# Tail of the expert phase: loading and use of the final norm gain, split of the final squares, and interleaving of the second-to-last pair's scatter with the last pair's hidden products

A Trainium2 kernel in raw Bass, reviewed for correctness before it was run.

## The reference

~~~python
import math
import jax, jax.numpy as jnp
from jax import lax
import numpy as np
D_MODEL = 2048
BATCH = 1
SEQ = 256
DEPTH = 1
M_HEADS = 4
M_HEAD_DIM = 256
M_WIDTH = M_HEADS * M_HEAD_DIM
M_CHUNK = 64
M_CONV = 4
A_HEADS = 8
A_HEAD_DIM = 128
A_WIDTH = A_HEADS * A_HEAD_DIM
MOBA_BLOCK = 256
MOBA_TOPK = 3
Q_CHUNK = 16
REL_BUCKETS = 32
REL_MAX_DIST = 128
N_GROUPS = 4
EXP_PER_GROUP = 8
N_EXPERTS = N_GROUPS * EXP_PER_GROUP
TOP_K_IN_GROUP = 2
D_FF_EXPERT = 256
N_BRANCH = 2
RMS_EPS = 1e-6
LN_EPS = 1e-5
IN_COLS = 4 * M_WIDTH + 2 * M_HEADS + 3 * A_WIDTH + N_BRANCH * D_MODEL
kernel_name = 'hybrid_mlstm_moba_hmoe'
def _split_cols(z):
    sizes = (M_WIDTH,) * 4 + (M_HEADS,) * 2 + (A_WIDTH,) * 3 + (D_MODEL,) * N_BRANCH
    idx, acc = [], 0
    for s in sizes[:-1]:
        acc += s
        idx.append(acc)
    return jnp.split(z, idx, axis=-1)
def rms_norm(x, g):
    xf = x.astype(jnp.float32)
    y = xf * lax.rsqrt(jnp.mean(xf * xf, axis=-1, keepdims=True) + RMS_EPS)
    return (y * g.astype(jnp.float32)).astype(x.dtype)
def causal_dwconv(x, w):
    c = x.shape[-1]
    return lax.conv_general_dilated(x, w[:, None, :], window_strides=(1,),
                                    padding=[(M_CONV - 1, 0)],
                                    dimension_numbers=('NWC', 'WIO', 'NWC'),
                                    feature_group_count=c)
def rel_bucket(n):
    n = jnp.maximum(n, 0)
    max_exact = REL_BUCKETS // 2
    nf = jnp.maximum(n, 1).astype(jnp.float32)
    large = max_exact + (jnp.log(nf / max_exact) / math.log(REL_MAX_DIST / max_exact)
                         * (REL_BUCKETS - max_exact)).astype(jnp.int32)
    large = jnp.minimum(large, REL_BUCKETS - 1)
    return jnp.where(n < max_exact, n, large)
def mlstm_chunkwise(q, k, v, ig, fg):
    B, S, H, dh = q.shape
    nc = S // M_CHUNK
    L = M_CHUNK
    def to_chunks(t):
        t = t.astype(jnp.float32).reshape((B, nc, L) + t.shape[2:])
        return jnp.moveaxis(jnp.moveaxis(t, 3, 2), 1, 0)
    qs = to_chunks(q)
    ks = to_chunks(k * (dh ** -0.5))
    vs = to_chunks(v)
    is_ = to_chunks(ig)
    fs = to_chunks(jax.nn.log_sigmoid(fg.astype(jnp.float32)))
    causal = jnp.tril(jnp.ones((L, L), dtype=bool))
    def step(carry, xs):
        C, n, m = carry
        qc, kc, vc, ic, fc = xs
        b = jnp.cumsum(fc, axis=-1)
        dlog = b[..., :, None] - b[..., None, :] + ic[..., None, :]
        dlog = jnp.where(causal, dlog, -jnp.inf)
        inter = b + m[..., None]
        mt = jnp.maximum(inter, jnp.max(dlog, axis=-1))
        dmat = jnp.exp(dlog - mt[..., None])
        wi = jnp.exp(inter - mt)
        s = jnp.einsum('bhtd,bhsd->bhts', qc, kc) * dmat
        num = (jnp.einsum('bhts,bhse->bhte', s, vc)
               + wi[..., None] * jnp.einsum('bhtd,bhde->bhte', qc, C))
        den = jnp.sum(s, axis=-1) + wi * jnp.einsum('bhtd,bhd->bht', qc, n)
        h = num / jnp.maximum(jnp.abs(den), jnp.exp(-mt))[..., None]
        bl = b[..., -1]
        endlog = bl[..., None] - b + ic
        m_new = jnp.maximum(bl + m, jnp.max(endlog, axis=-1))
        ws = jnp.exp(endlog - m_new[..., None])
        decay = jnp.exp(bl + m - m_new)
        wk = ws[..., None] * kc
        C = decay[..., None, None] * C + jnp.einsum('bhsd,bhse->bhde', wk, vc)
        n = decay[..., None] * n + jnp.sum(wk, axis=2)
        return (C, n, m_new), h
    init = (jnp.zeros((B, H, dh, dh), jnp.float32),
            jnp.zeros((B, H, dh), jnp.float32),
            jnp.zeros((B, H), jnp.float32))
    _, hs = lax.scan(step, init, (qs, ks, vs, is_, fs))
    h = jnp.moveaxis(jnp.moveaxis(hs, 0, 1), 2, 3)
    return h.reshape(B, S, H, dh)
def head_layernorm(h, g):
    mu = jnp.mean(h, axis=-1, keepdims=True)
    var = jnp.mean(jnp.square(h - mu), axis=-1, keepdims=True)
    y = (h - mu) * lax.rsqrt(var + LN_EPS)
    B, S, H, dh = h.shape
    return y.reshape(B, S, H * dh) * g.astype(jnp.float32)
def moba_attention(q, k, v, rel_bias):
    B, S, H, dh = q.shape
    f32 = jnp.float32
    nb = -(-S // MOBA_BLOCK)
    s_pad = nb * MOBA_BLOCK
    topk = min(MOBA_TOPK, nb)
    q = jnp.transpose(q, (0, 2, 1, 3)) * (dh ** -0.5)
    pad = ((0, 0), (0, 0), (0, s_pad - S), (0, 0))
    k = jnp.pad(jnp.transpose(k, (0, 2, 1, 3)), pad)
    v = jnp.pad(jnp.transpose(v, (0, 2, 1, 3)), pad)
    kblk = k.reshape(B, H, nb, MOBA_BLOCK, dh)
    vblk = v.reshape(B, H, nb, MOBA_BLOCK, dh)
    kmean = jnp.mean(kblk.astype(f32), axis=3)
    bidx = jnp.arange(B)[:, None, None, None]
    hidx = jnp.arange(H)[None, :, None, None]
    blk_off = jnp.arange(MOBA_BLOCK)
    nsel = topk * MOBA_BLOCK
    def chunk(ci):
        q0 = ci * Q_CHUNK
        qc = lax.dynamic_slice_in_dim(q, q0, Q_CHUNK, axis=2).astype(f32)
        qpos = q0 + jnp.arange(Q_CHUNK)
        own = q0 // MOBA_BLOCK
        gate = jnp.einsum('bhqd,bhnd->bhqn', qc, kmean)
        gate = jnp.where(jnp.arange(nb) < own, gate, -jnp.inf)
        _, idx = lax.top_k(gate, topk)
        valid = jnp.arange(topk) < own
        ksel = kblk[bidx, hidx, idx]
        vsel = vblk[bidx, hidx, idx]
        kpos = idx[..., None] * MOBA_BLOCK + blk_off
        bias_sel = rel_bias[rel_bucket(qpos[:, None, None] - kpos), hidx[..., None]]
        ls = jnp.einsum('bhqd,bhqkjd->bhqkj', qc, ksel.astype(f32)) + bias_sel
        ls = jnp.where(valid[:, None], ls, -jnp.inf)
        kown = lax.dynamic_slice_in_dim(k, own * MOBA_BLOCK, MOBA_BLOCK, axis=2)
        vown = lax.dynamic_slice_in_dim(v, own * MOBA_BLOCK, MOBA_BLOCK, axis=2)
        rel_own = qpos[:, None] - (own * MOBA_BLOCK + blk_off)[None, :]
        bias_own = jnp.transpose(rel_bias[rel_bucket(rel_own)], (2, 0, 1))
        lo = jnp.einsum('bhqd,bhjd->bhqj', qc, kown.astype(f32)) + bias_own
        lo = jnp.where(rel_own >= 0, lo, -jnp.inf)
        logits = jnp.concatenate([ls.reshape(B, H, Q_CHUNK, nsel), lo], axis=-1)
        p = jax.nn.softmax(logits.astype(f32), axis=-1)
        ps = p[..., :nsel].reshape(B, H, Q_CHUNK, topk, MOBA_BLOCK)
        po = p[..., nsel:]
        out = (jnp.einsum('bhqkj,bhqkjd->bhqd', ps, vsel.astype(f32))
               + jnp.einsum('bhqj,bhjd->bhqd', po, vown.astype(f32)))
        return out.astype(q.dtype)
    outs = lax.map(chunk, jnp.arange(S // Q_CHUNK))
    out = jnp.transpose(outs, (1, 2, 0, 3, 4)).reshape(B, H, S, dh)
    return jnp.transpose(out, (0, 2, 1, 3)).reshape(B, S, H * dh)
def hier_moe(h, w_grp, b_grp, w_exp, b_exp, w1, w3, w2):
    B, S, D = h.shape
    f32 = jnp.float32
    t = h.reshape(-1, D)
    pg = jax.nn.softmax((t @ w_grp).astype(f32) + b_grp.astype(f32), axis=-1)
    pg_top, g_sel = lax.top_k(pg, 1)
    el = ((t @ w_exp).astype(f32) + b_exp.astype(f32)).reshape(-1, N_GROUPS, EXP_PER_GROUP)
    el = jnp.take_along_axis(el, g_sel[:, :, None], axis=1)[:, 0]
    pe_top, e_sel = lax.top_k(jax.nn.softmax(el, axis=-1), TOP_K_IN_GROUP)
    w = pg_top * pe_top / jnp.sum(pe_top, axis=-1, keepdims=True)
    eid = g_sel * EXP_PER_GROUP + e_sel
    combine = jnp.sum(jax.nn.one_hot(eid, N_EXPERTS, dtype=f32) * w[..., None], axis=1)
    hid = jax.nn.silu(jnp.einsum('td,edf->tef', t, w1)) * jnp.einsum('td,edf->tef', t, w3)
    hid = hid * combine[..., None].astype(hid.dtype)
    out = jnp.einsum('tef,efd->td', hid, w2)
    return out.reshape(B, S, D).astype(h.dtype)
def hybrid_layer(x, norm1_g, w_in, conv_w, if_bias, mnorm_g, w_branch_m, w_branch_a,
                 w_out, rel_bias, norm2_g, w_grp, b_grp, w_exp, b_exp, w1, w3, w2):
    B, S, _ = x.shape
    h = rms_norm(x, norm1_g)
    z = h @ w_in
    qm, km, vm, om, im, fm, qa, ka, va, gm, ga = _split_cols(z)
    qk = jax.nn.silu(causal_dwconv(jnp.concatenate([qm, km], axis=-1), conv_w))
    qm, km = qk[..., :M_WIDTH], qk[..., M_WIDTH:]
    heads_m = lambda t: t.reshape(B, S, M_HEADS, M_HEAD_DIM)
    ig = im + if_bias[:M_HEADS]
    fg = fm + if_bias[M_HEADS:]
    hm = mlstm_chunkwise(heads_m(qm), heads_m(km), heads_m(vm), ig, fg)
    hm = (jax.nn.sigmoid(om.astype(jnp.float32)) * head_layernorm(hm, mnorm_g)).astype(x.dtype)
    heads_a = lambda t: t.reshape(B, S, A_HEADS, A_HEAD_DIM)
    ha = moba_attention(heads_a(qa), heads_a(ka), heads_a(va), rel_bias)
    y = jax.nn.sigmoid(gm) * (hm @ w_branch_m) + jax.nn.sigmoid(ga) * (ha @ w_branch_a)
    x = x + y @ w_out
    x = x + hier_moe(rms_norm(x, norm2_g), w_grp, b_grp, w_exp, b_exp, w1, w3, w2)
    return x
def setup_inputs(seed: int = 0) -> dict:
    key = jax.random.key(seed)
    ks = jax.random.split(key, 20)
    f32 = jnp.float32
    def nrm(k, shape, scale):
        return jax.random.normal(k, shape, f32) * scale
    i_bias = nrm(ks[4], (DEPTH, M_HEADS), 0.1)
    f_bias = jnp.linspace(3.0, 6.0, M_HEADS, dtype=f32)[None, :] + nrm(ks[5], (DEPTH, M_HEADS), 0.1)
    return {
        'x': nrm(ks[0], (BATCH, SEQ, D_MODEL), 1.0),
        'norm1_g': 1.0 + nrm(ks[1], (DEPTH, D_MODEL), 0.02),
        'w_in': nrm(ks[2], (DEPTH, D_MODEL, IN_COLS), D_MODEL ** -0.5),
        'conv_w': nrm(ks[3], (DEPTH, M_CONV, 2 * M_WIDTH), M_CONV ** -0.5),
        'if_bias': jnp.concatenate([i_bias, f_bias], axis=-1),
        'mnorm_g': 1.0 + nrm(ks[6], (DEPTH, M_WIDTH), 0.02),
        'w_branch_m': nrm(ks[7], (DEPTH, M_WIDTH, D_MODEL), M_WIDTH ** -0.5),
        'w_branch_a': nrm(ks[8], (DEPTH, A_WIDTH, D_MODEL), A_WIDTH ** -0.5),
        'w_out': nrm(ks[9], (DEPTH, D_MODEL, D_MODEL), D_MODEL ** -0.5),
        'rel_bias': nrm(ks[10], (REL_BUCKETS, A_HEADS), 0.5),
        'norm2_g': 1.0 + nrm(ks[11], (DEPTH, D_MODEL), 0.02),
        'w_grp': nrm(ks[12], (DEPTH, D_MODEL, N_GROUPS), D_MODEL ** -0.5),
        'b_grp': nrm(ks[13], (DEPTH, N_GROUPS), 0.01),
        'w_exp': nrm(ks[14], (DEPTH, D_MODEL, N_EXPERTS), D_MODEL ** -0.5),
        'b_exp': nrm(ks[15], (DEPTH, N_EXPERTS), 0.01),
        'w1': nrm(ks[16], (DEPTH, N_EXPERTS, D_MODEL, D_FF_EXPERT), D_MODEL ** -0.5),
        'w3': nrm(ks[17], (DEPTH, N_EXPERTS, D_MODEL, D_FF_EXPERT), D_MODEL ** -0.5),
        'w2': nrm(ks[18], (DEPTH, N_EXPERTS, D_FF_EXPERT, D_MODEL), D_FF_EXPERT ** -0.5),
        'final_g': 1.0 + nrm(ks[19], (D_MODEL,), 0.02),
    }
def reference(x, norm1_g, w_in, conv_w, if_bias, mnorm_g, w_branch_m, w_branch_a, w_out,
              rel_bias, norm2_g, w_grp, b_grp, w_exp, b_exp, w1, w3, w2, final_g):
    for l in range(DEPTH):
        x = hybrid_layer(x, norm1_g[l], w_in[l], conv_w[l], if_bias[l], mnorm_g[l],
                         w_branch_m[l], w_branch_a[l], w_out[l], rel_bias, norm2_g[l],
                         w_grp[l], b_grp[l], w_exp[l], b_exp[l], w1[l], w3[l], w2[l])
    return rms_norm(x, final_g)
_drawn_inputs = setup_inputs
def setup_inputs(seed=0):
    import zlib
    import numpy as np
    out = dict(_drawn_inputs(seed))
    spreads = {}
    factors = {'mnorm_g': 3.285, 'b_grp': 4.928, 'b_exp': 11.581, 'final_g': 8.509, 'norm2_g': 2.76}
    for name, (base, spread) in spreads.items():
        noise = np.random.default_rng([zlib.crc32(name.encode()), seed]).standard_normal(out[name].shape)
        drawn = base * np.exp(spread * noise) if base else spread * noise
        out[name] = __import__('jax').numpy.asarray(drawn.astype(out[name].dtype))
    for name, factor in factors.items():
        out[name] = (out[name] * factor).astype(out[name].dtype)
    return out
~~~

## The kernel before

This version passed the check below.

Parts that the change does not touch are left out, as marked.

~~~python
from contextlib import ExitStack, contextmanager
import numpy as np
import concourse.bass as bass
from concourse import mybir
F32 = mybir.dt.float32
F32R = mybir.dt.float32r
I32 = mybir.dt.int32
ALU = mybir.AluOpType
ACT = mybir.ActivationFunctionType
AX = mybir.AxisListType
ds = bass.ds
P = 128
T = 256
TT = T // P
D = 2048
DC = D // P
M_HEADS, M_DIM = 4, 256
M_WIDTH = M_HEADS * M_DIM
A_HEADS, A_DIM = 8, 128
A_WIDTH = A_HEADS * A_DIM
CONV = 4
BUCKETS, MAX_DIST = 32, 128
GROUPS, PER_GROUP = 4, 8
EXPERTS = GROUPS * PER_GROUP
FF = 256
FC = FF // P
RMS_EPS, LN_EPS = 1e-6, 1e-5
MASKED = -1e30
COL_QK, COL_V, COL_O = 0, 2 * M_WIDTH, 3 * M_WIDTH
COL_IF = 4 * M_WIDTH
COL_QA = COL_IF + 2 * M_HEADS
COL_KA, COL_VA = COL_QA + A_WIDTH, COL_QA + 2 * A_WIDTH
COL_GATES = COL_VA + A_WIDTH
UNIT = 256
HALF_K = DC // 2
RAW = 4
PAIR_HALVES = 4
WARM = 12
WARM_ROUTE, WARM_SELECT = 11, 10
EARLY = 12
HALF_LEAD, NO_LEAD = 5, 8
UNITS_QK = 2 * M_WIDTH // UNIT
UNITS_QKA = 2 * A_WIDTH // UNIT
UNITS_VO = 2 * M_WIDTH // UNIT
UNITS_VA = A_WIDTH // UNIT
UNITS_GATES = 2 * D // UNIT
UNITS_BRANCH = D // UNIT
UNITS_OUT = D // UNIT
UNIT_QKA = UNITS_QK
UNIT_VO = UNIT_QKA + UNITS_QKA
UNIT_VA = UNIT_VO + UNITS_VO
UNIT_GATES = UNIT_VA + UNITS_VA
UNIT_BRANCH = UNIT_GATES + UNITS_GATES
UNIT_OUT = UNIT_BRANCH + UNITS_BRANCH
UNITS = UNIT_OUT + UNITS_OUT
HALVES = 2 * UNITS
SLOTS = 64
PAIRS = 2 * T
CHUNKS = T // SLOTS
GROUPS_OUT = TT * D // 512
N_PAIRS = EXPERTS // 2
PARTS = 4
PART_K = DC // 2
REV = 384
G1_ROW, CONV_ROW, MN_ROW = 0, DC, DC + CONV * DC
G2_ROW = MN_ROW + M_WIDTH // P
PARAM_ROWS = G2_ROW + DC
# ... lines 68 to 98 left out
def layer(nc, x, norm1_g, w_in, conv_w, if_bias, mnorm_g, w_branch_m, w_branch_a, w_out, rel_bias,
          norm2_g, w_grp, b_grp, w_exp, b_exp, w1, w3, w2, final_g, onehot, out):
    ctx = ExitStack()
    with ctx:
# ... lines 103 to 110 left out
        def sem(name):
            return ctx.enter_context(nc.semaphore(name))
        KB = 1024
        AT_TOK = place["at"]
        AT_ACT = AT_TOK + 24 * KB
        AT_WRAW = AT_ACT + 32 * KB
        AT_WSPLIT = AT_WRAW + 32 * KB
        AT_GATES = AT_WSPLIT + 32 * KB
        AT_QK = AT_GATES + 32 * KB
        AT_SMALL = AT_QK + 32 * KB
# ... lines 121 to 137 left out
        fin = sb("fin", [P, TT, D], at=AT_TOK + 16 * KB)
        fin_g = sb("fin_g", [P, D], at=AT_TOK + 32 * KB)
        x2g = sb("x2g", [P, TT, D], at=AT_GATES)
        ident = sb("ident", [P, P])
# ... lines 142 to 150 left out
        AT_PHASE = place["at"]
# ... lines 152 to 163 left out
        AT_CONV = place["at"]
        bias_at = sb("bias_at", [P, A_HEADS, T])
        qk_now = sb("qk_now", [P, 8, T])
        AT_VA_NOW = place["at"]
# ... lines 168 to 171 left out
        AT_HM = place["at"]
        hm = sb("hm", [P, TT, M_DIM])
        aa_rows = [sb("aa_rows_01", [P, 2, T], at=AT_VA_NOW), sb("aa_rows_23", [P, 2, T], at=AT_HM)]
        AT_EARLY = AT_CONV + 20 * KB
# ... lines 176 to 202 left out
        AT_HID = place["at"]
# ... lines 204 to 216 left out
        AT_ONES_R = place["at"]
# ... lines 218 to 223 left out
        AT_SEL = place["at"]
        sel = sb("sel", [P, TT, PAIRS], F32R)
        rms_diag = sb("rms_diag", [P, TT, P])
        assert place["at"] <= AT_W2
        xe = [sb("xe_a", [P, DC, SLOTS], at=AT_QK), sb("xe_b", [P, DC, SLOTS], at=AT_QK + 4 * KB)]
        xe_first = sb("xe_first", [P, DC, SLOTS], at=AT_TOK + 52 * KB)
        ys_hi = sb("ys_hi", [P, D], F32R, at=AT_QK + 8 * KB)
# ... lines 231 to 244 left out
        ps = ctx.enter_context(nc.psum_tensor("ps", [P, 8, 512], F32))
        rev_dram = nc.dram_tensor("rev_dram", (A_HEADS, REV), F32, kind="Internal").ap()
        aa_dram = nc.dram_tensor("aa_dram", (M_HEADS, T), F32, kind="Internal").ap()
        max_dram = nc.dram_tensor("max_dram", (M_HEADS, T), F32, kind="Internal").ap()
# ... lines 249 to 263 left out
 sem(n) for n in ("if_products", "if_copied", "if_summed", "absf_ready", "expf_ready", "onef_ready", "lnf_ready",
# ... lines 265 to 298 left out
        rms_diag_ready, rms_summed, rank_read, x2_whole, x2_final, sel_first, w3_last = (sem(n) for n in (
            "rms_diag_ready", "rms_row_summed", "ranks_and_rms_row_read", "x2_whole", "x2_final", "first_choice_marked",
            "w3_last_quarter_loaded"))
        mix_ready, mix_turned, slots_ready, scattered, added, ys_rounded = (sem(n) for n in (
            "mix_ready", "mix_turned", "slots_ready", "scattered", "added", "ye_rounded"))
        fing_loaded, squares3, squares_total, out_stored, x2g_ready = (sem(n) for n in (
            "final_g_loaded", "squares3", "squares_total", "out_stored", "x2g_ready"))
        out_left = [sem("out_left_0"), sem("out_left_1")]
        out_right = [sem("out_right_0"), sem("out_right_1")]
        dve_x = sem("dve_expert_step")
        win_v = w_in.rearrange("(h k p) n -> p h k n", h=2, p=P)
        wout_v = w_out.rearrange("(h k p) n -> p h k n", h=2, p=P)
        wbm_v = w_branch_m.rearrange("(k p) n -> p k n", p=P)
        wba_v = w_branch_a.rearrange("(k p) n -> p k n", p=P)
        x_v = x.rearrange("(t p) d -> p t d", p=P)
        out_v = out.rearrange("(t p) d -> p t d", p=P)
        w1_v = w1.rearrange("e (p c) f -> p e c f", c=DC)
        w3_v = w3.rearrange("e (p c) f -> p e c f", c=DC)
        w2_v = w2.rearrange("e (p j) n -> p e j n", p=P)
        def group_place(g):
            return g % 4 // 2, g // 4 * 2 + g % 2
        def halves_sum(bank):
            return bank.rearrange("p (a n) -> p n a", a=2)
        tail_groups = [(0, 0), (1, 0), (0, 1), (1, 1), (0, 2), (1, 2), (0, 3), (1, 3)]
        tail_banks = (6, 7, 0, 1)
        LAST_COLUMNS = 5
        DVE_SQUARES = (0, 7)
        LAST = N_PAIRS - 1
        def gather_bank(c):
            return (c + 2) % 8 if c < 14 else c - 12
        def by_most(eng, experts):
            eng.wait_ge(tab_ready, 1)
            most = eng.value_load(most_i[0:1, 0:1], min_val=0, max_val=T)
            with eng.If(most < SLOTS + 1):
                experts(1)
            with eng.Else():
                experts(CHUNKS)
            eng.end_ifs()
        @contextmanager
        def passes(eng, chunks, steps=None, per=0):
            if chunks == 1:
                yield 0
            elif steps is None:
                with eng.Fori(0, chunks) as c:
                    yield c
            else:
                with steps.loop(0, chunks, per) as c:
                    yield c
        block = ctx.enter_context(nc.Block())
        @block.sync
        def _(sp):
            for t in range(TT):
                sp.dma_start(xin[:, t], x_v[:, t]).then_inc(x_loaded[t], 16)
            def load(slot, src, half):
                if half is not None:
                    sp.wait_ge(split, half + (1 - RAW))
                sp.dma_start(wraw[:, slot], src).then_inc(raw_loaded[slot], 16)
            def pair(col, half):
                for q in range(PAIR_HALVES):
                    load(q, win_v[:, q % 2, :, ds(col + (q // 2) * UNIT, UNIT)],
                         None if half is None else half + q)
            def pairs(start, units, col, unit):
                with sp.Fori(start, units // 2) as i:
                    pair(i * (2 * UNIT) + col, i * PAIR_HALVES + 2 * unit)
            pair(COL_QK, None)
            sp.dma_start(wif_raw[:], w_in[:, COL_IF:COL_QA].rearrange("(k p) n -> p k n", p=P)).then_inc(late_loaded, 16)
            sp.dma_start(ifb[:], if_bias.partition_broadcast(P)).then_inc(late_loaded, 16)
            sp.dma_start(relb[:], rel_bias).then_inc(late_loaded, 16)
            sp.dma_start(onehot_s[:], onehot).then_inc(late_loaded, 16)
# ... lines 368 to 412 left out
            def experts(chunks):
# ... lines 414 to 436 left out
                for n in range(4):
                    sp.wait_ge(y_summed, 4 * (chunks - 1) + n + 2)
                    cols = slice(n * 512, (n + 1) * 512)
                    for b in range(2):
                        sp.dma_start(w2s[0][b][:, :, cols], w2_v[:, 4 + b, :, cols]).then_inc(w2_loaded[0], 16)
                for i in range(2, HALF_LEAD - 1):
                    next_hidden(i)
# ... lines 444 to 452 left out
                        next_hidden(j * 2 + n)
                        next_rows(j * 2 + n, n)
                for part in range(PARTS):
                    parts_done(LAST - 1, part)
                    for b in range(2):
                        load_part(b, 2 * (LAST - 1) + b, part)
                rows_free(LAST - 1)
                load_rows_in_columns(0, LAST - 1, w2_fourteenth)
                for part in range(PARTS - 1):
                    parts_done(LAST, part)
                    for b in range(2):
                        load_part(b, 2 * LAST + b, part)
                parts_done(LAST, PARTS - 1)
                for first, loaded in ((DC // 2, w13_loaded[1][1]), (DC * 3 // 4, w3_last)):
                    for b in range(2):
                        load_steps(b, 2 * LAST + b, 1, first, first + DC // 4, loaded)
                rows_free(LAST)
                load_rows_in_columns(1, LAST, w2_last)
                load_final_g(chunks)
            def load_rows_in_columns(slot, i, loaded):
                for n in range(4):
                    cols = slice(n * 512, (n + 1) * 512)
                    for b in range(2):
                        sp.dma_start(w2s[slot][b][:, :, cols], w2_v[:, 2 * i + b, :, cols]).then_inc(loaded[n], 16)
            def load_final_g(chunks):
                sp.wait_ge(xe_ready, EXPERTS * chunks)
                sp.dma_start(fin_g[:], final_g.partition_broadcast(P)).then_inc(fing_loaded, 16)
            by_most(sp, experts)
            quarter = D // 4
            for t, first, end, ready, count in ((1, 0, 1, out_left[1], 1), (1, 1, 2, out_left[1], 2), (0, 0, 2, out_left[0], 1),
                                                (1, 2, 4, out_right[1], 2), (0, 2, 4, out_right[0], 2)):
                cols = slice(first * quarter, end * quarter)
                sp.wait_ge(ready, count)
                sp.dma_start(out_v[:, t, cols], fin[:, t, cols]).then_inc(out_stored, 16)
            sp.wait_ge(out_stored, 16 * 5)
        @block.gpsimd
        def _(pool):
            steps = Steps(pool, pool_s)
            for primed in (silu_done, hm_turned, ha_summed, br_lo, y_sum, y_ready, x2_ready, h_parts,
                           mix_turned, hid_turned, hid_ready, hidT_ready, slots_ready, y_summed, ys_ready, scattered, added):
                pool.sem_inc(primed, 1)
            steps.done(pool.memset(ident[:], 0.0))
            pool.affine_select(out=ident[:], in_=ident[:], compare_op=ALU.not_equal, fill=1.0, base=0,
                               pattern=[[-1, P]], channel_multiplier=1).then_inc(ident_ready, 1)
            for m in (before, mask_ts, mask_st):
                last = pool.memset(m[:], 0.0)
            pool.memset(upto[:], 1.0)
            pool.memset(power[:], -0.5)
            steps.done(pool.memset(ones[:], 1.0))
            def choose(m, keep, fill, base, pattern, mult):
                return pool.affine_select(out=m[:], in_=m[:], compare_op=keep, fill=fill, base=base,
                                          pattern=pattern, channel_multiplier=mult)
            choose(upto, ALU.is_ge, 0.0, 0, [[1, P]], -1)
            choose(before, ALU.is_ge, 1.0, 0, [[-1, P]], 1)
            choose(mask_ts, ALU.is_ge, MASKED, 0, [[-1, P]], 1)
            choose(mask_st, ALU.is_ge, MASKED, 0, [[1, P]], -1).then_inc(consts, 1)
            def root(col, n, turn):
                pool.wait_ge(root_go, turn)
                pool.tensor_tensor(stat[:, col:col + n], stat[:, col:col + n], power[:, 0:n], ALU.pow).then_inc(root_done, 1)
            for t in range(TT):
                root(2 + t, 1, t + 1)
            pool.wait_ge(acc_free, UNIT_VO)
            pool.memset(vm_now[:, :, M_DIM:], 1.0)
            with steps.loop(0, M_HEADS, 1) as i:
                pool.wait_ge(hm_turned, i + 1)
                pool.wait_ge(ha_summed, i * 2 + 1)
                pool.tensor_copy(qk_now[:, 0:4], qk[:, ds(i * 4, 4)])
                steps.done(pool.tensor_copy(qk_now[:, 4:8], qk[:, ds(i * 4 + 16, 4)]))
                q_now = qk_now[:, 4:8].rearrange("p (a k) t -> p a k t", k=2)[:, :, 0]
                pool.wait_ge(acc_free, UNIT_VA)
                pool.tensor_copy(vm_now[:, :, 0:M_DIM], tok[:, 0, :, ds(i * M_DIM, M_DIM)])
                pool.tensor_scalar(q_now, q_now, float(A_DIM) ** -0.5, None, ALU.mult)
                pool.wait_ge(acc_free, UNIT_GATES)
                pool.tensor_copy(va_now[:], tok[:, 2, :, ds(i * 2 * A_DIM, 2 * A_DIM)]).then_inc(staged, 1)
                root(36, 2, i + 3)
            pool.wait_ge(x2_ready, UNITS_OUT + 1)
            pool.iota(iota_e[:], pattern=[[1, EXPERTS]], base=-SLOTS, channel_multiplier=0,
                      allow_small_or_imprecise_dtypes=True)
            pool.iota(iota_s[:], pattern=[[1, PAIRS]], base=0, channel_multiplier=0,
                      allow_small_or_imprecise_dtypes=True).then_inc(iotas, 1)
            root(22, TT, M_HEADS + 3)
            pool.wait_ge(routed, 1)
            pool.iota(iota_c[:], pattern=[[SLOTS, CHUNKS], [1, SLOTS]], base=0,
                      channel_multiplier=0, allow_small_or_imprecise_dtypes=True).then_inc(iotas, 1)
            pool.wait_ge(fing_loaded, 16)
            for g, (t, n) in enumerate(tail_groups[:LAST_COLUMNS]):
                pool.wait_ge(x2_final, g + 1)
                cols = slice(n * 512, (n + 1) * 512)
                pool.tensor_tensor(x2g[:, t, cols], x2[:, t, cols], fin_g[:, cols], ALU.mult).then_inc(x2g_ready, 1)
            root(42, TT, M_HEADS + 4)
        @block.scalar
        def _(act):
            act.dma_start(param_rows[G1_ROW:CONV_ROW], norm1_g.rearrange("(r c) -> r c", c=P)).then_inc(par_loaded, 16)
            act.dma_start(param_rows[CONV_ROW:MN_ROW], conv_w.rearrange("j (r c) -> (j r) c", c=P)).then_inc(par_loaded, 16)
            act.dma_start(param_rows[MN_ROW:G2_ROW], mnorm_g.rearrange("(r c) -> r c", c=P)).then_inc(par_loaded, 16)
            act.dma_start(param_rows[G2_ROW:PARAM_ROWS], norm2_g.rearrange("(r c) -> r c", c=P)).then_inc(par_loaded, 16)
            for t in range(TT):
                act.wait_ge(x_loaded[t], 16)
                act.activation(xsq[:, t, 0:D // 2], xin[:, t, 0:D // 2], ACT.Square,
                               accum_out=stat[:, t:t + 1]).then_inc(squares, 1)
            def round_half(q, turn, half):
                act.wait_ge(raw_loaded[q % RAW], turn)
                if half is not None:
                    act.wait_ge(used, half - 1)
                act.activation(wsplit[:, q % 2, :, 0], wraw[:, q % RAW], ACT.Copy).then_inc(rounded, 1)
            def round_ahead(u, unit, i, last=False):
                for q in (2 * u + 2, 2 * u + 3):
                    round_half(q, i * 16 + (16 * (unit // 2 + q // RAW) + 16),
                               i * PAIR_HALVES + (2 * unit + q))
            for g in range(DC // 2):
                if g == 0:
                    act.wait_ge(raw_loaded[0], 16)
                    act.activation(wsplit[:, 0, 0:HALF_K // 2, 0], wraw[:, 0, 0:HALF_K // 2], ACT.Copy).then_inc(first_rounded, 1)
# ... lines 566 to 685 left out
            act.dma_start(wrt[:, :, GROUPS:GROUPS + EXPERTS], w_exp.rearrange("(c p) n -> p c n", p=P)).then_inc(moe_par, 16)
            act.dma_start(brt[:, 0:GROUPS], b_grp.partition_broadcast(P)).then_inc(moe_par, 16)
            act.dma_start(brt[:, GROUPS:], b_exp.partition_broadcast(P)).then_inc(moe_par, 16)
            def x2T_copy(u, n):
                act.wait_ge(x2_turned, n + 1)
                act.activation(x2T[:, u], ps[:, u], ACT.Copy).then_inc(x2T_ready, 1)
            def out_unit(i, u, end=False):
                n = i * 2 + u
                cols = ds(i * (2 * UNIT) + u * UNIT, UNIT)
                if not (end and u == 1):
                    round_one(UNIT_OUT, 2 * u + 3, i)
# ... lines 697 to 700 left out
                if end and u == 1:
                    for t in range(TT):
                        act.wait_ge(tile_turned, t + 1)
                        act.activation(x2T[:, u, :, t * P:(t + 1) * P],
                                       ps[:, u].rearrange("p (c t) -> p c t", c=2)[:, :, t * P:(t + 1) * P],
                                       ACT.Copy).then_inc(tile_copied, 1)
                        act.activation(x2hi[:, t, cols], x2u[:, u, t], ACT.Copy).then_inc(x2hi_ready, 1)
                    return
                act.wait_ge(x2_ready, n + 2)
                act.activation(x2hi[:, :, cols], x2u[:, u], ACT.Copy).then_inc(x2hi_ready, 1)
                if not first_unit(i, u):
                    act.wait_ge(squares2, n)
# ... lines 713 to 736 left out
            def silu_and_turn(s):
# ... lines 738 to 743 left out
                act.activation(hidT[:].rearrange("p f n -> p (f n)"), ps[:, 1, 0:FC * P], ACT.Copy).then_inc(hidT_ready, 1)
                act.wait_ge(scattered, s * GROUPS_OUT + 1)
            def ys_round(s, n, end):
                act.wait_ge(y_summed, s * 4 + (end + 1))
                act.activation(ys_hi[:, n * 512:end * 512], ps[:, 2 + n:2 + end].rearrange("p a n -> p (a n)"),
                               ACT.Copy).then_inc(ys_rounded, 1)
            def experts(chunks):
                act.activation(spare[:], ident[:, 0:1], ACT.Sigmoid)
                act.wait_ge(x2_whole, TT)
                with act.Fori(0, N_PAIRS if chunks > 1 else LAST) as i:
                    with passes(act, chunks) as c:
                        s = i * chunks + c
                        silu_and_turn(s)
                        ys_round(s, 0, 2)
                        ys_round(s, 2, 4)
                if chunks == 1:
                    silu_and_turn(LAST)
                    for n in range(4):
                        ys_round(LAST, n, n + 1)
                        if n == 2:
                            final_squares((1,))
                    final_squares((2, 3))
                else:
                    final_squares((1, 2, 3))
            def final_squares(groups):
                for g in groups:
                    t, n = tail_groups[g]
                    cols = slice(n * 512, (n + 1) * 512)
                    act.wait_ge(x2_final, g + 1)
                    act.activation(fin[:, t, cols], x2[:, t, cols], ACT.Square,
                                   accum_out=sq2[:, t, n:n + 1]).then_inc(squares3, 1)
            by_most(act, experts)
            final_squares((4, 5, 6))
            act.wait_ge(root_done, M_HEADS + 4)
            act.wait_ge(x2g_ready, LAST_COLUMNS)
            act.wait_ge(squares3, GROUPS_OUT)
            def scaled(t, cols):
                return act.activation(fin[:, t, cols], x2g[:, t, cols], ACT.Copy, scale=stat[:, 42 + t:43 + t])
            scaled(0, slice(0, D // 2)).then_inc(out_left[0], 1)
            scaled(0, slice(D // 2, D * 3 // 4)).then_inc(out_right[0], 1)
        @block.tensor
        def _(pe):
            pe.wait_ge(ident_ready, 1)
            for n in range(WARM):
                pe.matmul(ps[:, 6, 0:P], ident[:], ident[:], start=True, stop=True)
            def turn_pair(t, g):
                for c in range(2):
                    last = pe.matmul(ps[:, g, c * T + t * P:c * T + (t + 1) * P],
                                     xin[:, t, (2 * g + c) * P:(2 * g + c + 1) * P], diag[:, t], start=True, stop=True)
                return last
            pe.wait_ge(x_loaded[0], 16)
            pe.wait_ge(normed, 1)
            for g in range(DC // 2):
                turn_pair(0, g)
            pe.wait_ge(par_loaded, 16 * 4)
            pe.transpose(ps[:, 7, P:P + PARAM_ROWS], param_rows[:], ident[0:PARAM_ROWS, 0:PARAM_ROWS]).then_inc(param_turned, 1)
            pe.wait_ge(x_loaded[1], 16)
            pe.wait_ge(normed, 2)
            for g in range(DC // 2):
# ... lines 803 to 1062 left out
            def turn_mix(s):
# ... lines 1064 to 1068 left out
                last.then_inc(mix_turned, 1)
            def hidden(i, s, operands, between=((), (), (), ())):
                first = operands[1] is xe_first
                if not first:
                    pe.wait_ge(xe_ready, s * 2 + 2)
                pe.wait_ge(hid_ready, s + 1)
                for part in range(PARTS):
# ... lines 1076 to 1094 left out
                    for more in between[part]:
                        more()
            def turn(s):
                pe.wait_ge(hid_ready, s + 2)
                pe.wait_ge(hidT_ready, s + 1)
# ... lines 1100 to 1119 left out
            def scatter_group(bank, half, t, n):
                to_tokens = slot_of[:, half, t * P:(t + 1) * P]
                pe.matmul(ps[:, bank], to_tokens, ys_hi[:, n * 512:(n + 1) * 512], start=True, stop=False)
                return pe.matmul(ps[:, bank], to_tokens, ys_lo[n // 2][:, n % 2 * 512:(n % 2 + 1) * 512],
                                 start=False, stop=True)
            def scatter(s, half, groups):
                for g in groups:
                    if g % 4 == 0:
                        pe.wait_ge(ys_ready, s * 2 + (g // 4 + 2))
                    pe.wait_ge(added, s * GROUPS_OUT + max(1, g))
                    scatter_group(6 + g % 2, half, *group_place(g)).then_inc(scattered, 1)
            def experts(chunks):
                if chunks > 1:
                    def pair_in_chunks(i, load_no, slot, pieces=None):
                        with pe.Fori(0, chunks) as c:
                            s = i * chunks + c
                            hidden(i, s, xe)
                            turn(s)
                            rows(load_no, s, slot, pieces=pieces)
                            scatter(s, 0, range(GROUPS_OUT))
                    pair_in_chunks(0, 0, 0)
                    with pe.Fori(0, N_PAIRS // 2 - 2) as j:
                        pair_in_chunks(j * 2 + 1, j, 1)
                        pair_in_chunks(j * 2 + 2, j + 1, 0)
                    pair_in_chunks(LAST - 2, N_PAIRS // 2 - 2, 1)
                    pair_in_chunks(LAST - 1, None, 0, w2_fourteenth)
                    pair_in_chunks(LAST, None, 1, w2_last)
                    return
                hidden(0, 0, (xg[:, :, 0:SLOTS], xe_first))
                turn(0)
                rows(0, 0, 0)
                def hidden_and_scatter(i, half):
                    hidden(i, i, xe, [[lambda groups=groups: scatter(i - 1, half, groups)]
                                      for groups in ((0, 1), (2, 3), (), (4, 5))])
                    turn(i)
                    scatter(i - 1, half, (6, 7))
                with pe.Fori(0, N_PAIRS // 2 - 2) as j:
                    hidden_and_scatter(j * 2 + 1, 0)
                    rows(j, j * 2 + 1, 1)
                    hidden_and_scatter(j * 2 + 2, 1)
                    rows(j + 1, j * 2 + 2, 0)
                hidden_and_scatter(LAST - 2, 0)
                rows(N_PAIRS // 2 - 2, LAST - 2, 1)
                hidden_and_scatter(LAST - 1, 1)
                rows(None, LAST - 1, 0, pieces=w2_fourteenth)
                hidden_and_scatter(LAST, 0)
                def tail_scatter(groups, ys_parts):
                    pe.wait_ge(ys_ready, LAST * 2 + 1 + ys_parts)
                    for g in groups:
                        if g < 4:
                            pe.wait_ge(added, LAST * GROUPS_OUT + 1)
                        else:
                            pe.wait_ge(x2_final, g - 3)
                        scatter_group(tail_banks[g % 4], 1, *tail_groups[g]).then_inc(scattered, 1)
                rows(None, LAST, 1, (0, 1), w2_last)
                tail_scatter((0, 1), 1)
                rows(None, LAST, 1, (2, 3), w2_last)
                tail_scatter((2, 3), 2)
                tail_scatter((4, 5), 3)
                tail_scatter((6, 7), 4)
            by_most(pe, experts)
        @block.vector
        def _(dve):
            steps = Steps(dve, dve_s)
            def split_half(q, half_no):
                dve.wait_ge(rounded, half_no + 1)
                dve.tensor_tensor(wsplit[:, q % 2, :, 1], wraw[:, q % RAW], wsplit[:, q % 2, :, 0].bitcast(F32),
                                  ALU.subtract).then_inc(split, 1)
            def split_one(unit, q, i):
                split_half(q, i * PAIR_HALVES + (2 * unit + q))
            def sum_halves(outs, banks):
                for o, bank in zip(outs, banks):
                    last = dve.tensor_reduce(o, halves_sum(bank), AX.X, ALU.add)
                last.then_inc(acc_free, 1)
            def rms(col, out_col, n, turn):
                dve.tensor_scalar(stat[:, out_col:out_col + n], stat[:, col:col + n], 1.0 / D, RMS_EPS,
                                  ALU.mult, ALU.add).then_inc(root_go, 1)
                dve.wait_ge(root_done, turn)
            dve.memset(rev[:, 0:P], MASKED)
            dve.memset(pre[:, :, 0:CONV - 1], 0.0)
# ... lines 1200 to 1477 left out
            def x2_split(n, u, start):
                dve.wait_ge(x2hi_ready, n + 1)
                cols = ds(start, UNIT)
                dve.tensor_tensor(x2lo[:, :, cols], x2u[:, u], x2hi[:, :, cols].bitcast(F32),
                                  ALU.subtract).then_inc(x2lo_ready, 1)
            def out_pair(i):
# ... lines 1484 to 1510 left out
            def x2_split_tile(t):
                dve.wait_ge(x2hi_ready, UNITS_OUT + t)
                cols = slice(D - UNIT, D)
                dve.tensor_tensor(x2lo[:, t, cols], x2u[:, 1, t], x2hi[:, t, cols].bitcast(F32),
                                  ALU.subtract).then_inc(x2lo_ready, 1)
            dve.wait_ge(tile_summed, 1)
# ... lines 1517 to 1610 left out
            def copy_tokens(starts_at, s):
                dve.wait_ge(h_parts, s * PARTS + 1)
                for b, at in enumerate(starts_at):
                    dve.tensor_copy(xe[b][:], xg[:, :, ds(at, SLOTS)]).then_inc(xe_ready, 1)
            def make_mix(i, c, s):
                dve.wait_ge(mix_turned, s + 1)
# ... lines 1617 to 1623 left out
                last.then_inc(mix_ready, 1)
            def slots(s, half, free_at=None):
                dve.wait_ge(mix_turned, s + 2)
                if free_at is not None:
# ... lines 1628 to 1633 left out
                dve.tensor_tensor(slot_both[:], slot_rms[:], slot_w[:], ALU.mult).then_inc(slots_ready, 1)
            def gate(s):
                dve.wait_ge(sg_ready, s + 1)
                dve.wait_ge(slots_ready, s + 2)
                steps_x.done(dve.scalar_tensor_tensor(sg[:], ps[:, 0, 0:FF], slot_rms[:, 0:1], sg[:], ALU.mult, ALU.mult))
            def up(s):
                dve.wait_ge(h_parts, s * PARTS + (PARTS + 1))
                dve.wait_ge(hid_turned, s + 1)
# ... lines 1642 to 1644 left out
            def ys_split_part(rounded_at, n, end):
                dve.wait_ge(ys_rounded, rounded_at)
                dve.tensor_tensor(ys_lo[n // 2][:, n % 2 * 512:(n % 2 + end - n) * 512],
                                  ps[:, 2 + n:2 + end].rearrange("p a n -> p (a n)"),
                                  ys_hi[:, n * 512:end * 512].bitcast(F32), ALU.subtract).then_inc(ys_ready, 1)
            def ys_split(s):
                for h in range(2):
                    ys_split_part(s * 2 + (h + 1), 2 * h, 2 * h + 2)
            def add(s, groups):
                for g in groups:
                    dve.wait_ge(scattered, s * GROUPS_OUT + (g + 2))
                    dve.wait_ge(added, s * GROUPS_OUT + 1)
                    t, n = group_place(g)
                    cols = x2[:, t, n * 512:(n + 1) * 512]
                    dve.tensor_tensor(cols, cols, ps[:, 6 + g % 2], ALU.add).then_inc(added, 1)
            def tail_add(groups):
                for g in groups:
                    dve.wait_ge(scattered, LAST * GROUPS_OUT + (g + 2))
                    dve.wait_ge(added, LAST * GROUPS_OUT + 1)
                    t, n = tail_groups[g]
                    cols = x2[:, t, n * 512:(n + 1) * 512]
                    dve.tensor_tensor(cols, cols, ps[:, tail_banks[g % 4]], ALU.add).then_inc(x2_final, 1)
            def final_squares(groups):
                for g in groups:
                    t, n = tail_groups[g]
                    cols = slice(n * 512, (n + 1) * 512)
                    dve.wait_ge(x2_final, g + 1)
                    dve.scalar_tensor_tensor(fin[:, t, cols], x2[:, t, cols], 1.0, x2[:, t, cols], ALU.mult, ALU.mult,
                                             accum_out=sq2[:, t, n:n + 1]).then_inc(squares3, 1)
            def experts(chunks):
                steps_x.n = 0
                if chunks > 1:
                    gathered(1, DC)
                    make_x2()
                    with steps_x.loop(0, N_PAIRS, 2 * chunks) as i:
                        with steps_x.loop(0, chunks, 2) as c:
                            s = i * chunks + c
                            copy_tokens(starts_of(i, c), s)
                            make_mix(i, c, s)
                            slots(s, 0, s * GROUPS_OUT + 1)
                            gate(s)
                            up(s)
                            ys_split(s)
                            add(s, range(GROUPS_OUT))
                    dve.wait_ge(added, N_PAIRS * chunks * GROUPS_OUT + 1)
                    dve.memset(spare[:], 0.0).then_inc(x2_final, GROUPS_OUT)
                    final_squares(DVE_SQUARES)
                    return
                second, = starts_of(0, 0, (1,))
                gathered(1, EARLY)
                dve.tensor_copy(xe_first[:, 0:EARLY], xg[:, 0:EARLY, ds(second, SLOTS)]).then_inc(xe_ready, 1)
                gathered(EARLY + 1, DC)
                dve.tensor_copy(xe_first[:, EARLY:], xg[:, EARLY:, ds(second, SLOTS)]).then_inc(xe_ready, 1)
                make_mix(0, 0, 0)
                make_x2()
                slots(0, 0)
                gate(0)
                up(0)
                copy_tokens(starts_of(1, 0), 1)
                make_mix(1, 0, 1)
                def pair(i, half):
                    ys_split(i - 1)
                    slots(i, half, (i - 1) * GROUPS_OUT + 1)
                    add(i - 1, (0, 1, 2, 3))
                    gate(i)
                    up(i)
                    add(i - 1, (4, 5, 6, 7))
                with steps_x.loop(0, N_PAIRS // 2 - 1, 4) as j:
                    for n in (1, 2):
                        i = j * 2 + n
                        pair(i, n % 2)
                        copy_tokens(starts_of(i + 1, 0), i + 1)
                        make_mix(i + 1, 0, i + 1)
                pair(LAST, 1)
                ys_split_part(LAST * 2 + 1, 0, 1)
                ys_split_part(LAST * 2 + 2, 1, 2)
                tail_add((0, 1))
                final_squares(DVE_SQUARES[:1])
                ys_split_part(LAST * 2 + 3, 2, 3)
                tail_add((2,))
                ys_split_part(LAST * 2 + 4, 3, 4)
                tail_add((3, 4, 5, 6, 7))
                final_squares(DVE_SQUARES[1:])
            by_most(dve, experts)
            dve.wait_ge(squares3, GROUPS_OUT)
            steps_f = Steps(dve, squares_total)
            steps_f.done(dve.tensor_reduce(stat[:, 40:42], sq2[:, :, 0:4], AX.X, ALU.add))
            rms(40, 42, TT, M_HEADS + 4)
            dve.wait_ge(fing_loaded, 16)
            dve.wait_ge(x2g_ready, LAST_COLUMNS)
            for n in range(2):
                cols = slice(n * 512, (n + 1) * 512)
                dve.tensor_scalar(fin[:, 1, cols], x2g[:, 1, cols], stat[:, 43:44], None, ALU.mult).then_inc(out_left[1], 1)
            dve.wait_ge(x2_final, GROUPS_OUT)
            for t, n in ((1, 2), (1, 3), (0, 3)):
                cols = slice(n * 512, (n + 1) * 512)
                dve.scalar_tensor_tensor(fin[:, t, cols], x2[:, t, cols], stat[:, 42 + t:43 + t], fin_g[:, cols],
                                         ALU.mult, ALU.mult).then_inc(out_right[t], 1)
_INS = ["x", "norm1_g", "w_in", "conv_w", "if_bias", "mnorm_g", "w_branch_m", "w_branch_a", "w_out", "rel_bias",
        "norm2_g", "w_grp", "b_grp", "w_exp", "b_exp", "w1", "w3", "w2", "final_g"]
def kernel(**inputs):
    import numpy as _np
    import concourse.bacc as _bacc
    from concourse import mybir as _mybir
    from concourse.bass_utils import run_bass_kernel_spmd as _run
    nc = _bacc.Bacc("TRN2", target_bir_lowering=False, num_devices=1, dynamic_dma_scratch_size=1024)
    arrays, args = {}, []
    for name in _INS + ["onehot"]:
        a = _np.ascontiguousarray(bucket_onehot() if name == "onehot" else inputs[name])
        if name not in ("rel_bias", "final_g", "onehot"):
            a = a.reshape(a.shape[1:])
        arrays[f"in_{name}_dram"] = a
        args.append(nc.dram_tensor(f"in_{name}_dram", a.shape, _mybir.dt.from_np(a.dtype), kind="ExternalInput").ap())
    args.append(nc.dram_tensor("out_0_dram", (T, D), F32, kind="ExternalOutput").ap())
    layer(nc, *args)
# ... lines 1760 to 1762 left out
~~~

## The change

The change shortens the end of the kernel. The final gain arrives in four column blocks, so GpSimd can start `x2 * final_g` on the first columns without waiting for the whole row. The second-to-last pair's scatter groups move earlier among the last pair's hidden products, and VectorE's adds are spread between `slots`, `gate` and `up` to match. The last group's squares move from VectorE to ScalarE, so VectorE goes straight from its last add to the closing reduction.

~~~diff
--- before.py
+++ after.py
@@ -321,9 +321,9 @@
             return bank.rearrange("p (a n) -> p n a", a=2)
         tail_groups = [(0, 0), (1, 0), (0, 1), (1, 1), (0, 2), (1, 2), (0, 3), (1, 3)]
         tail_banks = (6, 7, 0, 1)
         LAST_COLUMNS = 5
-        DVE_SQUARES = (0, 7)
+        DVE_SQUARES = (0,)
         LAST = N_PAIRS - 1
         def gather_bank(c):
             return (c + 2) % 8 if c < 14 else c - 12
         def by_most(eng, experts):
@@ -475,9 +475,11 @@
                     for b in range(2):
                         sp.dma_start(w2s[slot][b][:, :, cols], w2_v[:, 2 * i + b, :, cols]).then_inc(loaded[n], 16)
             def load_final_g(chunks):
                 sp.wait_ge(xe_ready, EXPERTS * chunks)
-                sp.dma_start(fin_g[:], final_g.partition_broadcast(P)).then_inc(fing_loaded, 16)
+                for n in range(4):
+                    cols = slice(n * 512, (n + 1) * 512)
+                    sp.dma_start(fin_g[:, cols], final_g[cols].partition_broadcast(P)).then_inc(fing_loaded, 16)
             by_most(sp, experts)
             quarter = D // 4
             for t, first, end, ready, count in ((1, 0, 1, out_left[1], 1), (1, 1, 2, out_left[1], 2), (0, 0, 2, out_left[0], 1),
                                                 (1, 2, 4, out_right[1], 2), (0, 2, 4, out_right[0], 2)):
@@ -533,10 +535,10 @@
             root(22, TT, M_HEADS + 3)
             pool.wait_ge(routed, 1)
             pool.iota(iota_c[:], pattern=[[SLOTS, CHUNKS], [1, SLOTS]], base=0,
                       channel_multiplier=0, allow_small_or_imprecise_dtypes=True).then_inc(iotas, 1)
-            pool.wait_ge(fing_loaded, 16)
             for g, (t, n) in enumerate(tail_groups[:LAST_COLUMNS]):
+                pool.wait_ge(fing_loaded, 16 * (n + 1))
                 pool.wait_ge(x2_final, g + 1)
                 cols = slice(n * 512, (n + 1) * 512)
                 pool.tensor_tensor(x2g[:, t, cols], x2[:, t, cols], fin_g[:, cols], ALU.mult).then_inc(x2g_ready, 1)
             root(42, TT, M_HEADS + 4)
@@ -772,9 +774,9 @@
                     act.wait_ge(x2_final, g + 1)
                     act.activation(fin[:, t, cols], x2[:, t, cols], ACT.Square,
                                    accum_out=sq2[:, t, n:n + 1]).then_inc(squares3, 1)
             by_most(act, experts)
-            final_squares((4, 5, 6))
+            final_squares((4, 5, 6, 7))
             act.wait_ge(root_done, M_HEADS + 4)
             act.wait_ge(x2g_ready, LAST_COLUMNS)
             act.wait_ge(squares3, GROUPS_OUT)
             def scaled(t, cols):
@@ -1161,9 +1163,12 @@
                 hidden_and_scatter(LAST - 2, 0)
                 rows(N_PAIRS // 2 - 2, LAST - 2, 1)
                 hidden_and_scatter(LAST - 1, 1)
                 rows(None, LAST - 1, 0, pieces=w2_fourteenth)
-                hidden_and_scatter(LAST, 0)
+                scatter(LAST - 1, 0, (0, 1))
+                hidden(LAST, LAST, xe, [[lambda groups=groups: scatter(LAST - 1, 0, groups)]
+                                        for groups in ((2, 3), (4, 5), (), (6, 7))])
+                turn(LAST)
                 def tail_scatter(groups, ys_parts):
                     pe.wait_ge(ys_ready, LAST * 2 + 1 + ys_parts)
                     for g in groups:
                         if g < 4:
@@ -1714,24 +1719,30 @@
                         i = j * 2 + n
                         pair(i, n % 2)
                         copy_tokens(starts_of(i + 1, 0), i + 1)
                         make_mix(i + 1, 0, i + 1)
-                pair(LAST, 1)
+                ys_split(LAST - 1)
+                add(LAST - 1, (0, 1))
+                slots(LAST, 1, (LAST - 1) * GROUPS_OUT + 1)
+                add(LAST - 1, (2, 3))
+                gate(LAST)
+                add(LAST - 1, (4, 5))
+                up(LAST)
+                add(LAST - 1, (6, 7))
                 ys_split_part(LAST * 2 + 1, 0, 1)
                 ys_split_part(LAST * 2 + 2, 1, 2)
                 tail_add((0, 1))
                 final_squares(DVE_SQUARES[:1])
                 ys_split_part(LAST * 2 + 3, 2, 3)
                 tail_add((2,))
                 ys_split_part(LAST * 2 + 4, 3, 4)
                 tail_add((3, 4, 5, 6, 7))
-                final_squares(DVE_SQUARES[1:])
             by_most(dve, experts)
             dve.wait_ge(squares3, GROUPS_OUT)
             steps_f = Steps(dve, squares_total)
             steps_f.done(dve.tensor_reduce(stat[:, 40:42], sq2[:, :, 0:4], AX.X, ALU.add))
             rms(40, 42, TT, M_HEADS + 4)
-            dve.wait_ge(fing_loaded, 16)
+            dve.wait_ge(fing_loaded, 16 * 4)
             dve.wait_ge(x2g_ready, LAST_COLUMNS)
             for n in range(2):
                 cols = slice(n * 512, (n + 1) * 512)
                 dve.tensor_scalar(fin[:, 1, cols], x2g[:, 1, cols], stat[:, 43:44], None, ALU.mult).then_inc(out_left[1], 1)
~~~

## The check

The check is the build for the chip, then a run in the instruction-level simulator with its race detector on. The run must end, and the outputs must be finite and agree with the reference within bounds. The ways it can end:

A. it passes
B. a data race: two accesses to the same memory (SBUF, PSUM or DRAM) that nothing orders, a PSUM bank conflict among them
C. a semaphore race: a wait that different increments can meet, or an increment or clear that is not ordered with a wait and can change what the wait sees
D. deadlock or hang: instructions wait on each other for ever, whether the build finds the cycle, the simulator stops, or the run times out
E. NaN or inf turns up in an output or on the way
F. wrong values: finite, but they differ from the reference by more than the check allows
G. a read of memory that was never written or still holds another tile's data, or an access out of bounds
H. the build refuses the kernel: no space, an operand or instruction that the hardware rules do not allow, or a check of the builder such as low-precision accumulation
I. the chip stops the program with an error

## The review, before the run

**1. `fing_loaded` (least trust).** Before the change, one DMA added 16 and both readers waited for 16. Now SP issues four DMAs back to back with no wait between them: `sp.dma_start(fin_g[:, cols], final_g[cols].partition_broadcast(P)).then_inc(fing_loaded, 16)`. All four add to one semaphore, which ends at 64.

GpSimd waits with `pool.wait_ge(fing_loaded, 16 * (n + 1))`. For the first five `tail_groups`, n is 0, 0, 1, 1, 2, so the thresholds are 16, 16, 32, 32, 48. All of them are partial counts of a semaphore with four increments in flight.

The Trainium skill's "DMA: Bandwidth & Descriptors" says completion is not FIFO per issuing engine. A transfer's 16 counts come separately from up to 16 engines, and transfers sharing a semaphore can fill each other's counts. A value of 16 can therefore be a mixture of the four. It does not show that columns 0..511 are in `fin_g`. The later wait on `x2_final` orders only the adds, not the load.

Elsewhere the kernel gives each separately awaited piece its own semaphore: `x_loaded[t]`, `raw_loaded[slot]`, `loaded[n]` in `load_rows_in_columns`, and `w3_last`. Where several DMAs visibly share one, the wait shown is for the total (`par_loaded` 16 * 4, `out_stored` 16 * 5). VectorE's `16 * 4` here is sound; GpSimd's three thresholds are not. The ambiguous wait is itself what a detector reports, and the unordered read of `fin_g` follows from it.

**2. Deadlock in the new PE/VectorE order.** LAST = 15, so s = 14.
- `scatter(14, 0, (0, 1))` needs `ys_ready` 30: one primed, 28 from steps 0..13, and one from the first half of `ys_split(14)`. That split depends on `rows(14)`, already issued, and not on `hidden(15)`.
- Groups 2 and 3 need `added` 114 and 115, which are adds 0 and 1. VectorE now does these before `slots(15)`.
- Groups 4 and 5 after part 1 need adds 2 and 3, hence `slots(15)`, hence `mix_turned`. In the old order groups 2 and 3 sat at the same point and already needed an add behind `slots`, so the mix must be turned by then.
- Groups 6 and 7 after part 3 need adds 4 and 5, which now precede `up(15)`. `turn(15)` then needs `up`, whose h parts are complete. There is no cycle.

**3. PSUM banks 6 and 7.** Each scatter still waits on `added` at `s * GROUPS_OUT + max(1, g)`, and each add waits on `scattered`. The tail's first four groups still wait for `added` 121, after `up` and adds 6 and 7, and follow `rows(None, LAST, 1, (0, 1), w2_last)`, which waits for `hidT_ready` and so for ScalarE's read of bank 1; reuse of banks 0 and 1 stays ordered.

**4. `slot_of`, `ys_hi`, `ys_lo`.** Pair 14 reads half 0 while `slots(15, 1, ...)` writes half 1 with the same `free_at`. ScalarE still waits on `scattered` before rounding pair 15. Safe.

**5. Squares.** VectorE does group 0 and ScalarE does 1..7, in both branches, for a total of 8 = `GROUPS_OUT`. VectorE's later write of `fin[:, 1, 1536:2048]` follows its `squares3` wait, so ScalarE's scratch write is finished. Each `sq2` column is written once.

**6. Step counts.** `slots(LAST, ...)` and `gate(LAST)` still run once each outside the loop, so the `steps_x` counts are unchanged.

**7. Shapes and reuse of the `fin_g` bytes.** Four 512-column blocks cover D = 2048. The 1-D slice broadcast to 128 partitions matches each destination. The wait `xe_ready >= EXPERTS * chunks` still precedes all four DMAs; with one chunk it is 2 + 15 * 2 = 32.

**8. Numerics.** The formulas are unchanged and only the engine for one square differs. Columns 1536..2047 of the gain are read only after 64.

Chances: A 14%, B 10%, C 70%, D 3%, E 0.5%, F 1%, G 0.5%, H 1%, I 0%.

Forecast: C.

## The result

The version failed with a semaphore race.

~~~text
SemaphoreRace: Pool (I-1039) waits for semaphore $237 final_g_loaded >= 16, which can be met by SP (I-710) (incremented it to 16) and also by SP (I-713) (incremented it to 64): on hardware the wait may pass after either.
~~~

## The repair

A later version passed the same check. Against the failing version:

~~~diff
--- before.py
+++ after.py
@@ -295,20 +295,21 @@
                              "hidT_ready", "ye_summed", "ye_ready"))
         first_quarter = sem("first_quarter_of_w1_used")
         tile_summed, tile_added, tile_turned, tile_copied = (sem(n) for n in (
             "last_unit_first_tile_summed", "last_unit_first_tile_added", "last_unit_tile_turned", "last_unit_tile_copied"))
         rms_diag_ready, rms_summed, rank_read, x2_whole, x2_final, sel_first, w3_last = (sem(n) for n in (
             "rms_diag_ready", "rms_row_summed", "ranks_and_rms_row_read", "x2_whole", "x2_final", "first_choice_marked",
             "w3_last_quarter_loaded"))
         mix_ready, mix_turned, slots_ready, scattered, added, ys_rounded = (sem(n) for n in (
             "mix_ready", "mix_turned", "slots_ready", "scattered", "added", "ye_rounded"))
-        fing_loaded, squares3, squares_total, out_stored, x2g_ready = (sem(n) for n in (
-            "final_g_loaded", "squares3", "squares_total", "out_stored", "x2g_ready"))
+        fing_loaded = [sem(f"final_g_loaded_{n}") for n in range(4)]
+        squares3, squares_total, out_stored, x2g_ready = (sem(n) for n in (
+            "squares3", "squares_total", "out_stored", "x2g_ready"))
         out_left = [sem("out_left_0"), sem("out_left_1")]
         out_right = [sem("out_right_0"), sem("out_right_1")]
         dve_x = sem("dve_expert_step")
         win_v = w_in.rearrange("(h k p) n -> p h k n", h=2, p=P)
         wout_v = w_out.rearrange("(h k p) n -> p h k n", h=2, p=P)
         wbm_v = w_branch_m.rearrange("(k p) n -> p k n", p=P)
         wba_v = w_branch_a.rearrange("(k p) n -> p k n", p=P)
         x_v = x.rearrange("(t p) d -> p t d", p=P)
         out_v = out.rearrange("(t p) d -> p t d", p=P)
@@ -472,19 +473,19 @@
             def load_rows_in_columns(slot, i, loaded):
                 for n in range(4):
                     cols = slice(n * 512, (n + 1) * 512)
                     for b in range(2):
                         sp.dma_start(w2s[slot][b][:, :, cols], w2_v[:, 2 * i + b, :, cols]).then_inc(loaded[n], 16)
             def load_final_g(chunks):
                 sp.wait_ge(xe_ready, EXPERTS * chunks)
                 for n in range(4):
                     cols = slice(n * 512, (n + 1) * 512)
-                    sp.dma_start(fin_g[:, cols], final_g[cols].partition_broadcast(P)).then_inc(fing_loaded, 16)
+                    sp.dma_start(fin_g[:, cols], final_g[cols].partition_broadcast(P)).then_inc(fing_loaded[n], 16)
             by_most(sp, experts)
             quarter = D // 4
             for t, first, end, ready, count in ((1, 0, 1, out_left[1], 1), (1, 1, 2, out_left[1], 2), (0, 0, 2, out_left[0], 1),
                                                 (1, 2, 4, out_right[1], 2), (0, 2, 4, out_right[0], 2)):
                 cols = slice(first * quarter, end * quarter)
                 sp.wait_ge(ready, count)
                 sp.dma_start(out_v[:, t, cols], fin[:, t, cols]).then_inc(out_stored, 16)
             sp.wait_ge(out_stored, 16 * 5)
         @block.gpsimd
@@ -531,19 +532,19 @@
             pool.iota(iota_e[:], pattern=[[1, EXPERTS]], base=-SLOTS, channel_multiplier=0,
                       allow_small_or_imprecise_dtypes=True)
             pool.iota(iota_s[:], pattern=[[1, PAIRS]], base=0, channel_multiplier=0,
                       allow_small_or_imprecise_dtypes=True).then_inc(iotas, 1)
             root(22, TT, M_HEADS + 3)
             pool.wait_ge(routed, 1)
             pool.iota(iota_c[:], pattern=[[SLOTS, CHUNKS], [1, SLOTS]], base=0,
                       channel_multiplier=0, allow_small_or_imprecise_dtypes=True).then_inc(iotas, 1)
             for g, (t, n) in enumerate(tail_groups[:LAST_COLUMNS]):
-                pool.wait_ge(fing_loaded, 16 * (n + 1))
+                pool.wait_ge(fing_loaded[n], 16)
                 pool.wait_ge(x2_final, g + 1)
                 cols = slice(n * 512, (n + 1) * 512)
                 pool.tensor_tensor(x2g[:, t, cols], x2[:, t, cols], fin_g[:, cols], ALU.mult).then_inc(x2g_ready, 1)
             root(42, TT, M_HEADS + 4)
         @block.scalar
         def _(act):
             act.dma_start(param_rows[G1_ROW:CONV_ROW], norm1_g.rearrange("(r c) -> r c", c=P)).then_inc(par_loaded, 16)
             act.dma_start(param_rows[CONV_ROW:MN_ROW], conv_w.rearrange("j (r c) -> (j r) c", c=P)).then_inc(par_loaded, 16)
             act.dma_start(param_rows[MN_ROW:G2_ROW], mnorm_g.rearrange("(r c) -> r c", c=P)).then_inc(par_loaded, 16)
@@ -1735,19 +1736,20 @@
                 ys_split_part(LAST * 2 + 3, 2, 3)
                 tail_add((2,))
                 ys_split_part(LAST * 2 + 4, 3, 4)
                 tail_add((3, 4, 5, 6, 7))
             by_most(dve, experts)
             dve.wait_ge(squares3, GROUPS_OUT)
             steps_f = Steps(dve, squares_total)
             steps_f.done(dve.tensor_reduce(stat[:, 40:42], sq2[:, :, 0:4], AX.X, ALU.add))
             rms(40, 42, TT, M_HEADS + 4)
-            dve.wait_ge(fing_loaded, 16 * 4)
+            for loaded in fing_loaded:
+                dve.wait_ge(loaded, 16)
             dve.wait_ge(x2g_ready, LAST_COLUMNS)
             for n in range(2):
                 cols = slice(n * 512, (n + 1) * 512)
                 dve.tensor_scalar(fin[:, 1, cols], x2g[:, 1, cols], stat[:, 43:44], None, ALU.mult).then_inc(out_left[1], 1)
             dve.wait_ge(x2_final, GROUPS_OUT)
             for t, n in ((1, 2), (1, 3), (0, 3)):
                 cols = slice(n * 512, (n + 1) * 512)
                 dve.scalar_tensor_tensor(fin[:, t, cols], x2[:, t, cols], stat[:, 42 + t:43 + t], fin_g[:, cols],
                                          ALU.mult, ALU.mult).then_inc(out_right[t], 1)
~~~

## Why

**The fault.** The change splits one load of `fin_g` into four but keeps one semaphore. SP issues, with no wait between them, four trips of `sp.dma_start(fin_g[:, cols], final_g[cols].partition_broadcast(P)).then_inc(fing_loaded, 16)`. GpSimd then waits on that semaphore for partial counts: `pool.wait_ge(fing_loaded, 16 * (n + 1))`.

The first five entries of `tail_groups` have n = 0, 0, 1, 1, 2, so the thresholds are 16, 16, 32, 32, 48. All four loads together bring the semaphore to 64. Every GpSimd threshold is therefore below the total of increments that may be in flight at once.

Nothing fixes the order in which the four loads' counts arrive from different engines. The first 16 to arrive may belong to any of them or be a mixture, while the wait with n = 0 is meant to show that columns 0..511 have landed.

The message says this. Pool waits for `final_g_loaded >= 16`, "which can be met by SP (I-710) (incremented it to 16) and also by SP (I-713) (incremented it to 64)". The values count out the loads: 16 is one increment and 64 is four. The two numbers lie three apart, which fits four DMAs in a row. Two GpSimd waits have the threshold 16 (g = 0 and g = 1), and the message does not say which one is I-1039.

The version before was sound here. One DMA added 16, and both readers waited for 16.

**What removes it.** The repair makes four semaphores: `fing_loaded = [sem(f"final_g_loaded_{n}") for n in range(4)]`. Load n adds to its own: `.then_inc(fing_loaded[n], 16)`. GpSimd waits with `pool.wait_ge(fing_loaded[n], 16)`. In whichever branch of `by_most` runs, each semaphore gets a single increment of 16, so only the matching load can satisfy the wait.

This is a cure and not a silenced check. The wait now states exactly the columns that the following `tensor_tensor` reads, and it asks for that load's full count.

VectorE's new loop, `for loaded in fing_loaded: dve.wait_ge(loaded, 16)`, follows from the new layout. Its former `16 * 4` asked for the total of all four loads, and the message does not name it.

**What has nothing to do with it.** The repair leaves the rest of the change as it was: the earlier scatter of pair `LAST - 1`, the adds spread between `slots`, `gate` and `up`, `DVE_SQUARES = (0,)`, and `final_squares((4, 5, 6, 7))` on ScalarE. The repaired version passed the same check with all of these in place.

An alternative is to have GpSimd wait for `16 * 4` on the single semaphore. It would remove the ambiguity, but GpSimd could then start only after the whole gain had landed (not run).

**What is not settled.** The message names one wait with threshold 16. Whether the waits for 32 and 48 would be reported as well, or a data race on `fin_g`, is not shown. Nor is it shown which branch of `by_most` the checked inputs take.

## On a chip

Yes, it can do harm: by the Trainium skill's "DMA: Bandwidth & Descriptors", transfers in flight on one semaphore can fill each other's counts, and stale reads from this were observed on trn2. Here GpSimd could multiply `x2` by old bytes in `fin_g` and write wrong outputs with no error. The wait on `x2_final` may often hide it by timing, but it orders nothing about the load; no chip run is shown.

## The review in hindsight

The review was right, and it put the faulty place first. The deciding step was to list the thresholds with real numbers ("16, 16, 32, 32, 48") against a final value of 64, and to call them "partial counts of a semaphore with four increments in flight". It also separated VectorE's sound `16 * 4` from GpSimd's waits, and it chose the semaphore race over the data race because the ambiguous wait is what a detector reports.

Its closing of the other suspicions is supported by the repair, which passed with the same scatter order, adds and squares. The counts hold: the primed 1 plus 14 * 8 adds gives 113 before pair 14, so a wait for `added` 114 needs one more add, which VectorE now issues before `slots(LAST, ...)`.

One small looseness: `loaded[n]` in `load_rows_in_columns` was given as an example of a piece with its own semaphore. Each of those semaphores takes two DMAs (`for b in range(2)`), `w3_last` is likewise passed to `load_steps` for two values of b, and the waits on them are in lines left out. This does not touch the conclusion.

## What to carry to other kernels

When one DMA is split into several so that a reader can start early, count the semaphore's final value and compare it with every wait. A threshold below the total of the increments in flight does not say which piece landed, even if one engine issued the pieces in order. Give each piece that is awaited separately its own semaphore, or wait for the total.
